# A change to a kernel

A Trainium2 kernel in raw Bass. Each change is traced through the code before it is run; then its result is given, and at the end why.

## The inputs

From the reference program:

~~~python
D_MODEL = 1024
BATCH = 1
SEQ = 256
DEPTH = 1
PLE_DIM = 256
MOBA_HEADS = 8
MOBA_HEAD_DIM = D_MODEL // 16
MOBA_WIDTH = MOBA_HEADS * MOBA_HEAD_DIM
MOBA_BLOCK = 256
MOBA_TOPK = 3
MOBA_Q_CHUNK = 64
RET_HEADS = 4
RET_HEAD_DIM = D_MODEL // 8
RET_WIDTH = RET_HEADS * RET_HEAD_DIM
RET_CHUNK = 256
MIX_WIDTH = MOBA_WIDTH + RET_WIDTH
IN_PROJ_WIDTH = 3 * MOBA_WIDTH + 4 * RET_WIDTH
SEQ_PAD_MULTIPLE = 256
D_FF = 2816
CONV_WIDTH = 3
RMS_EPS = 1e-6
GN_EPS = 1e-5
CHUNK = 64
EPS = 1e-6
ROPE_THETA = 10000.0
A_HEADS = 8
A_DK = 64
A_DV = 64
CONV_K = 4
B_HEADS = 8
B_KV_HEADS = 2
B_HD = 64
IDX_HEADS = 8
IDX_HD = 64
TOPK_MAX = 256
N_GROUPS = 4
EXPERTS_PER_GROUP = 4
N_EXPERTS = N_GROUPS * EXPERTS_PER_GROUP
TOPK_IN_GROUP = 2
D_EXPERT = 256
A_QK_W = A_HEADS * A_DK
A_V_W = A_HEADS * A_DV
B_Q_W = B_HEADS * B_HD
B_KV_W = B_KV_HEADS * B_HD
CONV_W = 2 * A_QK_W + A_V_W
D_IN = sum(n for _, n in IN_SPLITS)
_drawn_inputs = setup_inputs
def setup_inputs(seed=0):
    out = dict(first_inputs(seed))
    for name, value in second_inputs(seed + 1).items():
        if name != "x":
            out[name + "_2"] = value
    return out
def setup_inputs(seed=0):
    import zlib
    import numpy as np
    out = dict(_drawn_inputs(seed))
    spreads = {}
    factors = {'ret_norm': 3.156,
     'conv_b': 2.995,
     'ple_norm': 20.898,
     'b_gate_2': 8.0,
     'a_norm_g_2': 13.444,
     'b_router_group_2': 40.295,
     'b_router_expert_2': 20.314,
     'final_norm_g_2': 8.005,
     'norm2_g_2': 3.646}
    for name, (base, spread) in spreads.items():
        noise = np.random.default_rng([zlib.crc32(name.encode()), seed]).standard_normal(out[name].shape)
        drawn = base * np.exp(spread * noise) if base else spread * noise
        out[name] = jnp.asarray(drawn.astype(out[name].dtype))
    for name, factor in factors.items():
        out[name] = (out[name] * factor).astype(out[name].dtype)
    return out
~~~

## The kernel

This version passes the check below. Parts that the changes do not touch are left out, as marked.

~~~python
from contextlib import ExitStack
import numpy as np
import concourse.bass as bass
from concourse import mybir
from concourse.alu_op_type import AluOpType as ALU
F32 = mybir.dt.float32
F32R = mybir.dt.float32r
I32 = mybir.dt.int32
ACT = mybir.ActivationFunctionType
AX_X = mybir.AxisListType.X
P = 128
S = 256
NT = S // P
D = 1024
KD = D // P
HD = 64
# ... lines 17 to 21 left out
CHUNK = 64
N_EXPERTS = 16
TOPK = 64
QUARTER = 1024
# ... lines 26 to 34 left out
(B_RQ, B_RK, B_RV, B_MQ, B_MK, B_MV, B_RG, B_WOUT) = (0, 1, 2, 3, 4, 5, 6, 7)
# ... lines 36 to 40 left out
B_AZ = B_PLE_GATE + 2
B_IQ = B_AZ + 1
B_KV = B_IQ + 1
B_BQ = B_KV + 1
B_AQ = B_BQ + 1
# ... lines 46 to 78 left out
def weight_stream(a):
# ... lines 80 to 82 left out
    for first, width in ((base, ret), (0, moba)):
# ... lines 84 to 100 left out
    at = 0
# ... lines 102 to 125 left out
    for q, w in enumerate(qs):
        out[q // 2, :, (q % 2) * QUARTER:(q % 2 + 1) * QUARTER] = w
    small = np.concatenate([col["small"], col["i_w"]], axis=1)
    router = np.concatenate([a["w_router_group_2"][0], a["w_router_expert_2"][0]], axis=1)
    smalls = [w.reshape(KD, P, -1).transpose(1, 0, 2).reshape(P, -1) for w in (small, router)]
    return out, np.ascontiguousarray(np.concatenate(smalls, axis=1))
STAGES = ("scores", "square", "fourth", "eighth", "inverse", "far", "second", "third", "solve")
DELTA_SCALAR = {"decay": 2, "begin": 0, "scores": 0, "square": 1, "fourth": 1, "eighth": 1, "inverse": 0, "far": 1,
                "second": 0, "third": 0, "solve": 1, "old": 0, "new": 0}
DELTA_VECTOR = {"decay": 4, "begin": 2, "scores": 4, "square": 2, "fourth": 2, "eighth": 1, "inverse": 1, "far": 2,
                "second": 1, "third": 1, "solve": 1, "old": 3, "new": 2}
def delta_slots():
    first, second = [("decay", 0), ("begin", 0)], [("decay", 1), ("begin", 1)]
    first += [(stage, 0) for stage in STAGES]
    second += [(stage, 1) for stage in STAGES]
    for at, step in ((3, ("new", 0)), (5, ("old", 1)), (7, ("new", 1))):
# ... lines 142 to 148 stand in the diff
ATTENTION = 1536 + 4096 + 2 * KD * S
HEAD_TICK = 19
FIRST_TICK = 10
LATE_MASKS = 2
DELTA_SLOTS = delta_slots()
# ... lines 154 to 160 left out
    at, out = 0, {}
# ... lines 162 to 204 left out
def shape_constants():
# ... lines 206 to 212 left out
    decay = np.where(lag[None] >= 0, np.exp(log_g[:, None, None] * np.maximum(lag, 0)[None]), 0.0) * P ** -0.5
# ... lines 214 to 218 left out
    row, column = i[:, None] % CHUNK, np.arange(CHUNK)[None, :]
# ... lines 220 to 230 left out
def program(nc, weights, smalls, x_in, p_in, vec_in, rows, con_in, slot_in, sel_in, pos_in, out):
    ctx = ExitStack()
    with ctx:
        made = {}
        def sem(name):
            if name not in made:
                made[name] = ctx.enter_context(nc.semaphore(name))
            return made[name]
# ... lines 239 to 258 left out
        x3 = x_sb[:, :].rearrange("p (t n) -> p t n", t=NT)
        tok_at = nc.sbuf_base
        tok = sb("tok", NT * D)
        tok3 = tok[:, :].rearrange("p (t n) -> p t n", t=NT)
# ... lines 263 to 276 left out
        bank = [ctx.enter_context(nc.psum_tensor(f"bank{i}", [P, 512], F32)) for i in range(8)]
        ident = con[:, CON["ident"]]
        final_stat = stat[:, 32:42].rearrange("p (n t) -> p n t", t=NT)
# ... lines 280 to 286 left out
        dist, decay = con1[:, 0:S], con1[:, S:]
# ... lines 288 to 290 left out
        (conv, act, ple, _, norm_row) = carve(1536, 2 * 512, 2 * 512, NT * D, NT * 512, D)
# ... lines 292 to 297 left out
        (aq, ak, av, az, gates) = carve(1536, 1024, 1024, 1024, 1024, 2 * KD * S)
        aq, ak, av, gates = (a.rearrange("p (f s) -> p f s", s=S) for a in (aq, ak, av, gates))
# ... lines 300 to 317 left out
        delta = [[half_stream(t, g) for g in range(2)] for t in range(NT)]
        r_sb = [carve(at, 1024)[0].rearrange("p (h c) -> p h c", c=P) for at in (ATTENTION + 7168, 0)]
        k_dec = [carve(at, 512)[0].rearrange("p (h c) -> p h c", c=HD) for at in (ATTENTION + 8448, 1024)]
        (state,) = carve(ATTENTION + 8192, S)
        v_new, o_tmp = (carve(ATTENTION + 7168 + 512 * i, 512)[0].rearrange("p (g n) -> p g n", g=2) for i in range(2))
        w_t = [carve(ATTENTION + 3584 * t + 256, 512)[0].rearrange("p (m c) -> p m c", c=P) for t in range(NT)]
        g_upper, g_tri = ([carve(ATTENTION + 3584 * t + 1792 * i + 768, 512)[0].rearrange("p (h c) -> p h c", c=CHUNK)
                           for t in range(NT)] for i in range(2))
        for of, at, name in ((g_upper, 0, "g_upper_first"), (g_tri, 4 * PLE_CHUNKS * S, "g_tri_first")):
# ... lines 327 to 330 left out
        (_, _, _, _, e_act, selectors, comb, comb_t, route, slot_con, slot_route, logit_rows) = carve(0, TILES * D, TILES * D, NT * SLOTS, TILES * S, 1024, DENSE * P, NT * N_EXPERTS, S, 354, SLOT_CON_N,
                          200, S)
# ... lines 333 to 367 left out
        (norm_row2,) = carve(ARENA - D, D)
# ... lines 369 to 377 left out
        exp_g = sb("exp_g", NT * 24)[:, :].rearrange("p (t n) -> p t n", t=NT)
# ... lines 379 to 384 left out
        logits, keys, first, second, masked = (routes(64 * i, NT * n) for i, n in enumerate((20, 16, 16, 16, 16)))
# ... lines 386 to 393 left out
        def chunk_rows(c):
            return slice(CHUNK * (c % 2), CHUNK * (c % 2 + 1))
# ... lines 396 to 401 left out
        def _(sp):
            for t in range(NT):
                sp.dma_start(x3[:, t, :], x_in[t * P:(t + 1) * P, :]).then_inc(sem("x_loaded"), 16)
# ... lines 405 to 408 left out
            def load_constants():
                for dst, src in ((con[:, P:CON_KEPT], con_in[:, P:CON_KEPT]), (con1, con_in[:, CON_KEPT:]),
                                 (small_raw[:, :], smalls), (p_raw, p_in)):
                    sp.dma_start(dst, src).then_inc(sem("constants_loaded"), 16)
                sp.dma_start(turns.bitcast(I32), pos_in).then_inc(sem("positions_loaded"), 16)
            for part, name in enumerate(("first_loaded", "half_loaded0")):
                own = slice(part * QUARTER, (part + 1) * QUARTER)
                sp.dma_start(raw[:, own], weights[0, :, own]).then_inc(sem(name), 16)
            for half in range(1, 3):
                load_half(half, half)
            sp.wait_ge(sem("first_low_half"), 3)
            for half in range(3, 6):
                sp.wait_ge(sem("lo_done"), 2 * half - 4)
                if half == 4:
                    sp.wait_ge(sem("first_low_half"), 4)
# ... lines 424 to 426 left out
            with sp.Fori(1, N_HALVES // 3 - 1) as i:
                for slot in range(3):
                    sp.wait_ge(sem("lo_done"), i * 6 + 2 * slot + 2)
                    load_half(i * 3 + (3 + slot), slot)
            for half in range(N_HALVES - N_HALVES % 3, N_HALVES):
                sp.wait_ge(sem("lo_done"), 2 * half - 4)
                load_half(half, half % 3)
            for h in range(SLOT_HALVES):
                s, q = SLOT_ORDER[2 * h]
                tile, expert = EXPERT_TILES[s]
                if h < RING // 2:
                    sp.wait_ge(sem("lo_done"), N_QUARTERS + 2 * h - 4)
                elif h < RING // 2 + 2:
                    sp.wait_ge(sem("quarter_done"), 4 * (B_MOE + 2))
                elif h < SLOT_RING:
                    sp.wait_ge(sem("gathered"), KD + 2)
                else:
                    freed = 2 * (h - SLOT_RING) + 2
                    sp.wait_ge(sem("slot_lo_done"), split_count(freed))
                    if SLOT_ORDER[freed - 1][1] == WHOLE:
                        sp.wait_ge(sem("quarter_done"), N_QUARTERS + freed)
# ... lines 448 to 450 left out
                else:
                    if (expert, q) == (0, 0):
                        sp.wait_ge(sem("overflow_ready"), 1)
                        spare_group = sp.value_load(overflow_group[0:1, :], min_val=0, max_val=GROUPS - 1)
# ... lines 455 to 463 stand in the diff
                part = slice(r % RING * QUARTER + i * (QUARTER // 2), r % RING * QUARTER + (i + 1) * (QUARTER // 2))
                return nc.gpsimd.tensor_tensor(w_lo[:, part], raw[:, part], w_hi[:, part].bitcast(F32), ALU.subtract)
            def lo(n, r):
# ... lines 467 to 481 left out
        def _(act_e):
# ... lines 483 to 504 left out
            def prepare_root():
                act_e.wait_ge(sem("constants_made"), 1)
                nc.scalar.activation(eps[:, 2:3], eps[:, 0:1], ACT.Sqrt)
# ... lines 508 to 597 left out
            act_e.dma_start(norm_row, rows["final_norm"].partition_broadcast(P)).then_inc(sem("norm_row_loaded"), 16)
# ... lines 599 to 701 left out
            def turn_halves(u):
                act_e.wait_ge(sem("sines_made"), 2 * (u - 24))
                n = 768 if u == 26 else 1024
                for block in range(P // 32):
                    other = block ^ 1
                    act_e.dma_start(turned[u][32 * block:32 * block + 32, 0:n], unturned[32 * other:32 * other + 32, 0:n])\
                        .then_inc(sem("halves_turned"), 16)
            def conv2_first(n, dst, fs=range(4)):
                for f in fs:
                    act_e.wait_ge(sem("quarter_done"), 4 * (B_AQ + n) + f // 2 * 2 + 2)
# ... lines 712 to 737 left out
            def delta_stage(n, stage, t, g):
# ... lines 739 to 741 left out
                if DELTA_SCALAR[stage]:
                    act_e.wait_ge(sem(f"delta_ready{g}"), n + 1)
# ... lines 744 to 751 left out
                elif stage == "solve":
                    act_e.wait_ge(sem("w_made"), 4 * t + 3 + g)
                    own = slice(HD * g, HD * g + HD)
                    copy(w_t[t][own, :, :], bank_part(first, 0, P)[own, :, :])
            def delta_step(n, kind, t):
                if kind == "decay":
                    for g in range(2):
                        act_e.wait_ge(sem(f"delta_ready{g}"), n + 1)
# ... lines 760 to 776 left out
            for q in range(4 * B_IQ, 4 * B_WOUT2):
# ... lines 778 to 791 left out
                if tick == 8:
                    act_e.wait_ge(sem("quarter_done"), 4 * B_KV + 4)
# ... lines 794 to 855 left out
            act_e.dma_start(norm_row2, rows["final_norm_2"].partition_broadcast(P)).then_inc(sem("expert_constants"), 16)
# ... lines 857 to 866 left out
            for t in range(NT):
                act_e.wait_ge(sem("x_normed"), NT * len(NORMED) + t + 1)
                nc.scalar.activation(tok_hi[t], tok3[:, t, :], ACT.Copy).then_inc(sem("tok_hi_done"), 1)
# ... lines 870 to 919 left out
            for i, (s, q) in enumerate(SLOT_ORDER):
# ... lines 921 to 923 left out
                    y_first(s - 2)
                if q == 2 and s:
                    turned_copy(s - 1)
# ... lines 927 to 934 stand in the diff
                    of = slice(c * 512, (c + 1) * 512)
                    nc.scalar.activation(final_squares[:, t, of], x3[:, t, of], ACT.Square, scale=D ** -0.5,
                                         accum_out=final_stat[:, c, t:t + 1]).then_inc(sem("final_squares"), 1)
            act_e.wait_ge(sem("final_made"), 1)
            nc.scalar.activation(final_stat[:, 3, :], final_stat[:, 2, :], ACT.Sqrt).then_inc(sem("final_scalar"), 1)
            act_e.wait_ge(sem("final_made"), 2)
            nc.scalar.activation(tok3[:, 1, :], tok3[:, 1, :], ACT.Copy, scale=final_stat[:, 4, 1:2])\
                .then_inc(sem("final_scalar"), 1)
            act_e.wait_ge(sem("final_scalar"), 2)
            act_e.dma_start(out[P:2 * P, :], tok3[:, 1, :]).then_inc(sem("stored"), 16)
        @block.tensor
        def _(pe):
            mm = nc.tensor.matmul
            def three(dst, w, h, start, stop, weight_stationary, in_two=False):
                passes = ((0, 0), (0, 1), (1, 0)) if weight_stationary else ((0, 0), (1, 0), (0, 1))
                for n, (i, j) in enumerate(passes):
                    a, b = (w[i], h[j]) if weight_stationary else (h[j], w[i])
                    if in_two and n == 1:
                        for t in range(NT):
                            c = slice(t * P, (t + 1) * P)
                            mm(dst[:, c], a, b[:, c], start=False, stop=False, skip_group_check=True)
# ... lines 956 to 962 stand in the diff
                pe.wait_ge(sem("lo_done"), n + 1)
            def await_pair(u):
                if u >= 2:
# ... lines 966 to 1069 left out
            def pair_scores(n, q3, k3, kf):
# ... lines 1071 to 1073 left out
                for t in range(NT):
                    for odd in range(2):
                        own = slice(HD * odd, HD * odd + HD)
# ... lines 1077 to 1098 left out
            def ret_scores(h):
# ... lines 1100 to 1103 left out
                mm(s[:, S:384], rk[:, h, P:S], rq[:, h, P:S], start=True, stop=True).then_inc(sem("ret_scores"), 1)
            def ret_out(h):
# ... lines 1106 to 1113 left out
                mm(o[:, P:S], s[:, S:384], rv[:, 1, e], start=False, stop=True).then_inc(sem("ret_out"), 1)
# ... lines 1115 to 1166 left out
            def mix_turn(ks, stored=0):
                if stored:
                    pe.wait_ge(sem("head_stored"), stored)
# ... lines 1170 to 1180 left out
            for n, (c, f) in enumerate(WOUT_ORDER):
# ... lines 1182 to 1186 left out
                pe.wait_ge(sem("mix_lo_done"), 2 * f + 2)
# ... lines 1188 to 1292 left out
            def index_scores(x):
# ... lines 1294 to 1302 left out
                for h in heads:
                    odd, j = h % 2, (h - heads[0]) // 2
                    own = slice(HD * odd, HD * odd + HD)
# ... lines 1306 to 1309 left out
            def turn_values():
                pe.wait_ge(sem("values_read"), 1)
                for g in range(2):
                    pe.wait_ge(sem(f"delta_scalar{g}"), DELTA_SCALAR["decay"])
# ... lines 1314 to 1345 left out
            def second_middle(tick):
# ... lines 1347 to 1357 left out
                if tick == HEAD_TICK + HEAD_PAIRS + 2:
                    for g in range(2):
                        pe.wait_ge(sem(f"delta_scalar{g}"), delta_count(DELTA_SCALAR, DELTA_SLOTS[:1]))
# ... lines 1361 to 1383 left out
            def spread_roots(i):
                pe.wait_ge(sem("roots_widened"), 1)
                for f in range(2):
                    for t in range(NT):
                        of = roots_wide[:, t, (4 * i + 2 * f) * HD:(4 * i + 2 * f + 2) * HD]
                        ins = mm(bank[4 + i][:, f * S + t * P:f * S + (t + 1) * P], of, ident, start=True, stop=True)
                ins.then_inc(sem("roots_spread"), 1)
            def delta_await(n, groups, late=(0, 0)):
                for g in groups:
# ... lines 1393 to 1400 stand in the diff
                    delta_await(n, (0, 1))
                pe.wait_ge(sem("g_masked_ready"), 2 * (t + 1))
                for b, mask, x in ((6, "tri", g_upper[t]), (7, "upper", g_tri[t])):
                    for g in range(2):
                        ins = mm(bank[b][:, S * g:S * g + S], con[:, CON[mask]], x[:, g::2, :], start=True, stop=True)
                        if b == 7:
                            ins.then_inc(sem(f"delta_ready{g}"), 1)
            def delta_begin(n, t):
                pe.wait_ge(sem("k_normed"), 2)
                pe.wait_ge(sem("silu_done"), 6)
                for g, (dst, src) in enumerate(((bank[5], av), (bank[4], ak))):
# ... lines 1412 to 1423 stand in the diff
                        for c in range(2):
                            rows = chunk_rows(c)
                            ins = mm(bank[b][rows, column + m * w:column + (m + 1) * w], lhs[rows, m, :], rhs[rows, m, :],
# ... lines 1427 to 1440 stand in the diff
                    each(first, 0, fourth_t, d["square"])
                    ins = each(second, 0, d["square"], d["pair"])
                elif stage == "eighth":
                    each(first, 0, fourth_t, d["near"])
                    ins = each(second, 0, d["near"], inverse_t)
                elif stage == "inverse":
                    ins = each(second, 0, d["square"], inverse_t)
                elif stage == "far":
                    m_, m_t = (bank_part(first, 0, P)[:, :, i * CHUNK:(i + 1) * CHUNK] for i in range(2))
                    for dst, lhs, rhs in ((m_, inverse_t, d["far"]), (m_t, d["far"], inverse_t)):
                        for m in range(4):
                            for c in range(2):
                                rows = chunk_rows(c)
# ... lines 1454 to 1459 left out
                ins.then_inc(sem(f"delta_ready{g}"), 1)
            def delta_solve(n, t):
                delta_await(n, (0, 1))
                def keys(c):
                    rows = chunk_rows(c)
                    for m in range(4):
                        for g in range(2):
                            d, own = delta[t][g], slice(HD * g, HD * g + HD)
# ... lines 1468 to 1471 left out
                def values(g):
                    d = delta[t][g]
                    for m in range(4):
                        for c in range(2):
                            rows = chunk_rows(c)
                            ins = mm(bank_part(5 + 2 * g, 0, CHUNK)[rows, m, :], d["far"][rows, m, :], d["pair"][rows, m, 0:HD],
                                     start=True, stop=True)
                    ins.then_inc(sem(f"delta_ready{g}"), 1)
                keys(0)
                values(0)
# ... lines 1482 to 1492 stand in the diff
                                     lhs[own, m, l0:l0 + CHUNK], state[own, m * HD:(m + 1) * HD], start=True, stop=True)
                            if column and m == 3:
                                ins.then_inc(sem(f"delta_ready{g}"), 1)
            def new_values(n, c):
                t, rows = c // 2, chunk_rows(c)
                if c == 1:
                    delta_await(n, (0, 1))
                if c > 1:
# ... lines 1501 to 1524 stand in the diff
                elif kind == "begin":
                    delta_begin(n, of)
                elif kind == "old":
                    old_state(n, of)
                elif kind == "solve":
# ... lines 1530 to 1535 stand in the diff
            def beside(block_):
                first = 4 * (block_ - B_IQ)
                return {"beside": lambda f: second_beside(first + f)}
            def with_middle(block_):
                first = 4 * (block_ - B_IQ)
                return beside(block_) | {"middle": lambda f: second_middle(first + f)}
            feature_project(B_IQ, 25, middle=lambda f: small_turn() if f == 0 else None)
# ... lines 1543 to 1554 left out
            for i in range(2):
                for f in range(4):
# ... lines 1557 to 1564 left out
                    if f == 0:
                        pe.wait_ge(sem("mix_lo_done"), 12 + 4 * i)
# ... lines 1567 to 1637 left out
            def gather_groups(ks):
                for k in ks:
                    if k >= 4:
                        pe.wait_ge(sem("slot_h_lo"), k // 2 * 2 - 2)
                    gather(bank[4 + k % 4][:, :], k, slice(0, GROUPS * P)).then_inc(sem("gathered"), 1)
# ... lines 1643 to 1762 left out
        def _(dve):
# ... lines 1764 to 1769 left out
            def rsqrt(y, root, v_, done=None, count=1):
# ... lines 1771 to 1774 left out
                if done:
                    ins.then_inc(sem(done), 1)
# ... lines 1777 to 1891 left out
                ins.then_inc(sem("mix_lo_done"), 1)
# ... lines 1893 to 2050 left out
            def double_norm():
# ... lines 2052 to 2054 left out
                V.tensor_scalar(tok3[:, 0, :], ple3[:, 0, :], tile_stat[:, 0, 10:11], None, ALU.mult).then_inc(sem("x_normed"), 1)
# ... lines 2056 to 2067 left out
            def first_out(t):
                V.tensor_scalar(x3[:, t, :], ple3[:, t, :], tile_stat[:, t, 11:12], None, ALU.mult).then_inc(sem("first_out"), 1)
# ... lines 2070 to 2081 left out
            def spread(column, n):
                return column.unsqueeze(2).broadcast_to([column.shape[0], column.shape[1], n])
# ... lines 2084 to 2103 left out
            def rope_sines(u):
                if u > 25:
                    dve.wait_ge(sem("halves_turned"), 16 * (P // 32) * (u - 25))
                for i in range(2):
                    plain, before_turn, _, sines, _ = rope_part(u, i)
                    dve.wait_ge(sem("quarter_done"), 4 * (B_IQ + u - 25) + 2 * i + 2)
# ... lines 2110 to 2112 left out
            def rope_cosines(u):
                for i in range(2):
                    plain, _, _, _, cosines = rope_part(u, i)
                    V.tensor_tensor(plain, plain, cosines, ALU.mult).then_inc(sem("cosines_made"), 1)
            def rope(u, x):
                dve.wait_ge(sem("halves_turned"), 16 * (P // 32) * (u - 24))
                for i in range(2):
                    plain, _, after_turn, _, _ = rope_part(u, i)
# ... lines 2121 to 2166 left out
            def choose_keys():
                tiles = [(chosen[t], best[:, 8 * t:8 * t + 8]) for t in range(NT)]
                rounds = [0]
                def step(make):
# ... lines 2171 to 2185 left out
            def delta_masks(t):
                dve.wait_ge(sem("small_made"), 3)
                for dst, mask in ((g_upper[t], "upper_c"), (g_tri[t], "tri_c")):
                    V.tensor_tensor(dst, each_of(con[:, CON[mask]], HEADS), spread(decay_g[:, t, :], CHUNK), ALU.mult)\
                        .then_inc(sem("g_masked_ready"), 1)
# ... lines 2191 to 2224 left out
            def second_decay(n, t, b):
                for g in range(2):
                    dve.wait_ge(sem(f"delta_scalar{g}"), delta_count(DELTA_SCALAR, DELTA_SLOTS[:n + 1]) + 6 - b)
                for g in range(2):
                    d, done, of = delta[t][g], sem(f"delta_vector{g}"), bank_part(b, S * g, CHUNK)
                    for name, mask in ((("far", "far_c"), ("near", "near_c")), (("qk_t", "tri_c"), ("near_t", "near_tc")))[b - 6]:
                        V.tensor_tensor(d[name], of, each_of(con[:, CON[mask]], 4), ALU.mult).then_inc(done, 1)
            def delta_decay(n, t):
                if t:
                    return second_decay(n, t, 7)
                for g in range(2):
                    d, done = delta[t][g], sem(f"delta_vector{g}")
                    dve.wait_ge(sem(f"delta_scalar{g}"), delta_count(DELTA_SCALAR, DELTA_SLOTS[:n + 1]))
                    for name, of, mask in (("far", "near", "far_c"), ("qk_t", "near_t", "tri_c"), ("near", "near", "near_c"),
                                           ("near_t", "near_t", "near_tc")):
                        V.tensor_tensor(d[name], first_decay[of][:, 4 * g:4 * g + 4, :], each_of(con[:, CON[mask]], 4), ALU.mult)\
                            .then_inc(done, 1)
            def delta_begin(n, t):
# ... lines 2243 to 2245 left out
                dve.wait_ge(sem("delta_ready0"), n + 1)
                V.tensor_tensor(r_sb[t][:, :, 0:HD], val, spread(beta_half[:, t, :], HD), ALU.mult)\
                    .then_inc(sem("delta_vector0"), 1)
# ... lines 2249 to 2259 stand in the diff
                fourth_t, inverse_t = d["pair"][:, :, 0:CHUNK], d["pair"][:, :, CHUNK:P]
                dve.wait_ge(sem(f"delta_ready{g}"), n + 1)
                def made(ins):
# ... lines 2263 to 2269 stand in the diff
                    made(V.tensor_tensor(d["qk_t"], high, d["qk_t"], ALU.mult))
                elif stage == "square":
                    made(V.tensor_copy(fourth_t, low))
                    made(V.tensor_tensor(inverse_t, each_of(con[:, CON["ident_c"]], 4), d["near_t"], ALU.subtract))
                elif stage == "fourth":
                    made(V.tensor_copy(fourth_t, whole[:, :, 0:CHUNK]))
                    made(V.tensor_tensor(inverse_t, whole[:, :, CHUNK:P], inverse_t, ALU.add))
                elif stage in ("eighth", "inverse"):
                    made(V.tensor_tensor(inverse_t, low, inverse_t, ALU.add))
                elif stage == "far":
                    m_, m_t = (bank_part(4 + 2 * g, 0, P)[:, :, i * CHUNK:(i + 1) * CHUNK] for i in range(2))
                    made(V.tensor_copy(d["m_both"][:, :, 0:CHUNK], m_))
                    made(V.tensor_tensor(d["m_both"][:, :, CHUNK:P], each_of(con[:, CON["ident_c"]], 4), m_t, ALU.subtract))
                elif stage in ("second", "third"):
                    made(V.tensor_tensor(d["square" if stage == "second" else "far"], each_of(con[:, CON["ident_c"]], 4), low,
                                         ALU.subtract))
                else:
# ... lines 2287 to 2292 stand in the diff
                for g, own, done, cross in groups:
# ... lines 2294 to 2302 stand in the diff
                        last = spread(exp_g[own, t, 16 + 4 * (c % 2):20 + 4 * (c % 2)], HD)
                        V.tensor_tensor(x, x, last, ALU.mult).then_inc(done, 1)
            def new_state(n, c):
                t, rows = c // 2, chunk_rows(c)
                if c >= 2:
                    for g in range(2):
                        dve.wait_ge(sem(f"delta_vector{g}"), delta_count(DELTA_VECTOR, DELTA_SLOTS[:n]))
                for g in range(2):
                    own = slice(HD * g, HD * g + HD)
                    dve.wait_ge(sem(f"delta_ready{g}"), n + 1)
                    x, fresh = four(state[own, 0:S]), four(bank[5 + 2 * g][own, S:512])
                    if c == 0:
# ... lines 2315 to 2328 stand in the diff
                for n in (2 * pairs - 4, 2 * pairs - 3):
                    if n >= 0:
                        store_head(HEADS + n, 512 + HD * n)
# ... lines 2332 to 2353 left out
            norm_k(0)
            norm_k(1)
            silu2(2, av)
# ... lines 2357 to 2363 stand in the diff
                if kind == "decay":
                    delta_decay(n, of)
                elif kind == "begin":
                    delta_begin(n, of)
                elif kind == "old":
                    old_state(n, of)
                elif kind == "new":
                    new_state(n, of)
# ... lines 2372 to 2377 stand in the diff
                at = 8 * (1 - i) + 2 * f
                x = gates[:, at:at + 2, :]
                V.scalar_tensor_tensor(x, x, 1.0, pair(u)[f % 2][:, :].rearrange("p (f s) -> p f s", s=S),
# ... lines 2381 to 2384 left out
            for g in range(2):
                dve.wait_ge(sem(f"delta_vector{g}"), delta_count(DELTA_VECTOR, DELTA_SLOTS))
# ... lines 2387 to 2401 left out
            for t in range(NT):
                o = tok3[:, t, 0:512].rearrange("p (h c) -> p h c", c=HD)
                V.tensor_tensor(o, o, spread(o_roots[:, 8 * t:8 * t + 8], HD), ALU.mult).then_inc(sem("o_gated"), 1)
# ... lines 2405 to 2428 left out
            for t in range(NT):
                V.tensor_scalar(tok3[:, t, :], x3[:, t, :], stat[:, 4 + t:5 + t], None, ALU.mult).then_inc(sem("x_normed"), 1)
# ... lines 2431 to 2454 left out
            V.tensor_tensor(group_exp, glog, spread(group_max, 4), ALU.subtract).then_inc(sem("choice_in_ready"), 1)
# ... lines 2456 to 2462 left out
            for t in range(NT):
                dve.wait_ge(sem("tok_hi_done"), t + 1)
                dve.wait_ge(sem("norm_turned"), 20)
                V.tensor_tensor(tok_lo[t], tok3[:, t, :], tok_hi[t].bitcast(F32), ALU.subtract).then_inc(sem("tok_lo_done"), 1)
# ... lines 2467 to 2600 left out
            def final_add(t, c):
                dve.wait_ge(sem("scattered"), NT * c + t + 1)
                part = x3[:, t, c * 512:(c + 1) * 512]
                V.tensor_tensor(part, (bank[0], bank[6], bank[7], bank[1])[2 * t + c][:, :], part, ALU.add)\
                    .then_inc(sem("x_summed"), 1)
            def final_gain(t, c):
# ... lines 2607 to 2627 stand in the diff
    a = {name: np.asarray(value) for name, value in a.items()}
    weights, smalls = weight_stream(a)
    sel = np.zeros((N_EXPERTS, DENSE, P), np.float32)
# ... lines 2631 to 2648 left out
    rows = {name: ap[name] for name in ("final_norm", "final_norm_2")}
# ... lines 2650 to 2653 left out
~~~

## The check

Each version is built for the chip and then run in the instruction-level simulator with its race detector on. The run must end, and the outputs must be finite and agree with the reference within bounds. A version can fail by a data race, a semaphore race, a deadlock, NaN or inf, wrong values, a read of memory that it has not written, or a refusal by the build. The simulator fills memory that was never written with NaN and refuses most reads of bytes that still belong to an earlier tile.

## Change 1, to the kernel above

~~~diff
--- before.py
+++ after.py
@@ -142,7 +142,7 @@
         second.insert(at, step)
     return first + second + [("old", 2), ("new", 2), ("old", 3), ("new", 3)]
 def delta_count(table, slots):
-    short = sum(step in slots for step in (("old", 3), ("new", 3)))
+    short = sum(step in slots for step in (("old", 2), ("new", 3)))
     return sum(table[kind] for kind, _ in slots) - (short if table is DELTA_VECTOR else 0)
 NORMED = (3,)
 ROOT_ROWS = (0, 1, 4,)
@@ -455,9 +455,11 @@
                     at = spare_group * (3 * GROUP_EXPERTS) + at
                 src = weights[bass.ds(at, 1), :, :].rearrange("a p n -> (a p) n")
                 sp.dma_start(slot_raw(h), src).then_inc(sem(f"slot_loaded{h % SLOT_RING}"), 16)
-            sp.wait_ge(sem("final_made"), 3)
-            sp.dma_start(out[0:P, :], tok3[:, 0, :]).then_inc(sem("stored"), 16)
-            sp.wait_ge(sem("stored"), 16 * NT)
+            for c in range(2):
+                of = slice(c * 512, (c + 1) * 512)
+                sp.wait_ge(sem("final_made"), 3 + c)
+                sp.dma_start(out[0:P, of], tok3[:, 0, of]).then_inc(sem("stored"), 16)
+            sp.wait_ge(sem("stored"), 16 * 3)
         @block.gpsimd
         def _(pool):
             def lo_half(r, i):
@@ -927,8 +929,8 @@
                 if (s, q) == SLOT_ORDER[-2]:
                     turned_copy(s)
                 slot_hi_quarter(i + LEAD)
+            prepare_root()
             y_first(len(EXPERT_TILES) - 1)
-            prepare_root()
             for c in range(2):
                 for t in range(NT):
                     act_e.wait_ge(sem("x_summed"), 8 + NT * c + t + 1)
@@ -956,7 +958,7 @@
                     else:
                         ins = mm(dst, a, b, start=start and n == 0, stop=stop and n == 2, skip_group_check=True)
                 return ins
-            IN_TWO = (2, 4 * B_MQ + 2, 4 * B_IQ + 1, 4 * B_KV + 1, 4 * B_AQ + 2)
+            IN_TWO = (2, 4 * B_RK + 1, 4 * B_BQ + 1, 4 * B_MQ + 2, 4 * B_IQ + 1, 4 * B_KV + 1, 4 * B_AQ + 2)
             def quarter(q):
                 return w_hi[:, ring(q)], w_lo[:, ring(q)]
             def await_quarter(n):
@@ -1393,8 +1395,6 @@
                     pe.wait_ge(sem(f"delta_scalar{g}"), delta_count(DELTA_SCALAR, DELTA_SLOTS[:n]))
                     pe.wait_ge(sem(f"delta_vector{g}"), delta_count(DELTA_VECTOR, DELTA_SLOTS[:n]) - late[g])
             def unread(n, stage, t):
-                if stage == "scores":
-                    return tuple(1 + g + LATE_MASKS * t for g in range(2))
                 return (1, 1) if stage == "fourth" and DELTA_SLOTS[n - 1][0] == "old" else (0, 0)
             def delta_decay(n, t):
                 if n:
@@ -1412,12 +1412,24 @@
                     for f in range(4):
                         ins = nc.tensor.transpose(dst[:, f * P:(f + 1) * P], src[:, f, t * P:(t + 1) * P], ident)
                     ins.then_inc(sem(f"delta_ready{g}"), 1)
+            def delta_scores(n, t):
+                delta_await(n, (0, 1), tuple(1 + g + LATE_MASKS * t for g in range(2)))
+                pe.wait_ge(sem("mix_lo_done"), 12)
+                for column, other in ((0, ak), (S, aq)):
+                    for m in range(4):
+                        for turn in range(2):
+                            for g in range(2):
+                                c = (turn + g) % 2
+                                own = slice(HD * g, HD * g + HD)
+                                chunk = slice(t * P + c * CHUNK, t * P + (c + 1) * CHUNK)
+                                ins = mm(bank[5 + 2 * g][chunk_rows(c), column + m * CHUNK:column + (m + 1) * CHUNK],
+                                         ak[own, m, chunk], other[own, m, chunk], start=True, stop=True)
+                                if column and m == 3 and turn:
+                                    ins.then_inc(sem(f"delta_ready{g}"), 1)
             def delta_stage(n, stage, t, g):
                 d, first, second = delta[t][g], 4 + 2 * g, 5 + 2 * g
                 at = HD * g
-                delta_await(n, (0, 1) if stage == "scores" else (g,), unread(n, stage, t))
-                if stage == "scores":
-                    pe.wait_ge(sem("mix_lo_done"), 12)
+                delta_await(n, (g,), unread(n, stage, t))
                 def each(b, column, lhs, rhs):
                     w = rhs.shape[2]
                     for m in range(4):
@@ -1427,14 +1439,7 @@
                                      start=True, stop=True)
                     return ins
                 fourth_t, inverse_t = d["pair"][:, :, 0:CHUNK], d["pair"][:, :, CHUNK:P]
-                if stage == "scores":
-                    for column, other in ((0, ak), (S, aq)):
-                        for m in range(4):
-                            for c in range(2):
-                                chunk = slice(t * P + c * CHUNK, t * P + (c + 1) * CHUNK)
-                                ins = mm(bank[second][chunk_rows(c), column + m * CHUNK:column + (m + 1) * CHUNK],
-                                         ak[at:at + HD, m, chunk], other[at:at + HD, m, chunk], start=True, stop=True)
-                elif stage == "square":
+                if stage == "square":
                     each(first, 0, d["near_t"], d["near"])
                     ins = each(second, 0, d["near"], d["near_t"])
                 elif stage == "fourth":
@@ -1482,11 +1487,19 @@
                 pe.wait_ge(sem("w_made"), 4 * t + 2)
                 keys(1)
                 values(1)
+            def chunk_value(c, g, m):
+                return v_new[chunk_rows(c), g, m * HD:(m + 1) * HD] if c else delta[0][g]["u"][chunk_rows(0), m, :]
+            def chunk_out(c, g, m):
+                rows = chunk_rows(c)
+                return mm(bank[5 + 2 * g][rows, m * HD:(m + 1) * HD], delta[c // 2][g]["qk_t"][rows, m, :],
+                          chunk_value(c, g, m), start=True, stop=True)
             def old_state(n, c):
                 t, rows = c // 2, chunk_rows(c)
                 delta_await(n, (0, 1), (1, 1) if c == 3 else (0, 0))
-                for column, lhs, l0 in ((0, w_t[t], rows.start), (S, aq, t * P + rows.start)):
+                for i, (column, lhs, l0) in enumerate(((0, w_t[t], rows.start), (S, aq, t * P + rows.start))):
                     for m in range(4):
+                        if c == 3:
+                            chunk_out(2, i, m)
                         for g in range(2):
                             own = slice(HD * g, HD * g + HD)
                             ins = mm(bank[4 + 2 * g][rows, column + m * HD:column + (m + 1) * HD],
@@ -1501,24 +1514,24 @@
                     for g in range(2):
                         pe.wait_ge(sem(f"delta_scalar{g}"), delta_count(DELTA_SCALAR, DELTA_SLOTS[:n]))
                         pe.wait_ge(sem(f"delta_vector{g}"), delta_count(DELTA_VECTOR, DELTA_SLOTS[:n - 1]) + 1)
-                def value(g, m):
-                    return v_new[rows, g, m * HD:(m + 1) * HD] if c else delta[0][g]["u"][rows, m, :]
                 def fresh(g, m):
-                    mm(bank[5 + 2 * g][HD * g:HD * g + HD, S + m * HD:S + (m + 1) * HD], k_dec[t][rows, 2 * m + g, :],
-                       value(g, m), start=True, stop=True)
-                if c:
+                    return mm(bank[5 + 2 * g][HD * g:HD * g + HD, S + m * HD:S + (m + 1) * HD],
+                              k_dec[t][rows, 2 * m + g, :], chunk_value(c, g, m), start=True, stop=True)
+                if c in (1, 2):
                     for m in range(4):
                         for g in range(2):
-                            fresh(g, m)
-                for g in range(2):
-                    if c == 0:
-                        delta_await(n, (g,))
+                            ins = fresh(g, m)
+                            if c == 2 and m == 3:
+                                ins.then_inc(sem(f"delta_ready{g}"), 1)
+                if c != 2:
+                    for g in range(2):
+                        if c == 0:
+                            delta_await(n, (g,), (1, 1))
+                            for m in range(4):
+                                fresh(g, m)
                         for m in range(4):
-                            fresh(g, m)
-                    for m in range(4):
-                        ins = mm(bank[5 + 2 * g][rows, m * HD:(m + 1) * HD], delta[t][g]["qk_t"][rows, m, :], value(g, m),
-                                 start=True, stop=True)
-                    ins.then_inc(sem(f"delta_ready{g}"), 1)
+                            ins = chunk_out(c, g, m)
+                        ins.then_inc(sem(f"delta_ready{g}"), 1)
             def delta_step(n, kind, of):
                 if kind == "decay":
                     delta_decay(n, of)
@@ -1530,6 +1543,8 @@
                     delta_solve(n, of)
                 elif kind == "new":
                     new_values(n, of)
+                elif kind == "scores":
+                    delta_scores(n, of)
                 else:
                     for g in range(2):
                         delta_stage(n, kind, of, g)
@@ -2249,11 +2264,15 @@
                 dve.wait_ge(sem("delta_ready1"), n + 1)
                 V.tensor_tensor(r_sb[t][:, :, HD:P], k, spread(exp_g[:, t, 0:8], HD), ALU.mult)\
                     .then_inc(sem("delta_vector1"), 1)
+                if not t:
+                    decayed_keys(t)
+                if t:
+                    second_decay(n - 1, t, 6)
+            def decayed_keys(t):
+                k = bank[4][:, :].rearrange("p (h c) -> p h c", c=HD)
                 for g in range(2):
                     V.tensor_tensor(k_dec[t][:, g::2, :], k[:, g::2, :], spread(exp_g[:, t, 8 + g:16:2], HD), ALU.mult)\
                         .then_inc(sem(f"delta_vector{g}"), 1)
-                if t:
-                    second_decay(n - 1, t, 6)
             def delta_stage(n, stage, t, g):
                 d, b = delta[t][g], 5 + 2 * g
                 low, high, whole = bank_part(b, 0, CHUNK), bank_part(b, S, CHUNK), bank_part(b, 0, P)
@@ -2263,7 +2282,7 @@
                     ins.then_inc(sem(f"delta_vector{g}"), 1)
                 if stage == "scores":
                     if t:
-                        dve.wait_ge(sem(f"delta_vector{g}"), delta_count(DELTA_VECTOR, DELTA_SLOTS[:n]))
+                        dve.wait_ge(sem(f"delta_vector{g}"), delta_count(DELTA_VECTOR, DELTA_SLOTS[:n]) - 1)
                     made(V.tensor_tensor(d["near"], low, d["near"], ALU.mult))
                     made(V.tensor_tensor(d["near_t"], low, d["near_t"], ALU.mult))
                     made(V.tensor_tensor(d["far"], low, d["far"], ALU.mult))
@@ -2287,6 +2306,21 @@
                     made(V.tensor_copy(d["u"], low))
             def four(x):
                 return x.rearrange("p (m c) -> p m c", c=HD)
+            def old_out(c):
+                t, rows = c // 2, chunk_rows(c)
+                for g in range(2):
+                    V.tensor_tensor(four(o_tmp[rows, g, :]), four(bank[4 + 2 * g][rows, S:512]),
+                                    spread(exp_g[rows, t, g:8:2], HD), ALU.mult).then_inc(sem(f"delta_vector{g}"), 1)
+            def chunk_out(c):
+                rows = chunk_rows(c)
+                for g in range(2):
+                    o = tok3[rows, c // 2, 0:512].rearrange("p (m two c) -> p m two c", two=2, c=HD)[:, :, g, :]
+                    inside = four(bank[5 + 2 * g][rows, 0:S])
+                    if c == 0:
+                        ins = V.tensor_copy(o, inside)
+                    else:
+                        ins = V.tensor_tensor(o, inside, four(o_tmp[rows, g, :]), ALU.add)
+                    ins.then_inc(sem(f"delta_vector{g}"), 1)
             def old_state(n, c):
                 t, rows = c // 2, chunk_rows(c)
                 groups = [(g, slice(HD * g, HD * g + HD), sem(f"delta_vector{g}"), bank[4 + 2 * g]) for g in range(2)]
@@ -2294,9 +2328,12 @@
                     dve.wait_ge(sem(f"delta_ready{g}"), n + 1)
                     V.tensor_tensor(four(v_new[rows, g, :]), delta[t][g]["u"][rows, :, :], four(cross[rows, 0:S]),
                                     ALU.subtract).then_inc(done, 1)
-                for g, own, done, cross in groups:
-                    V.tensor_tensor(four(o_tmp[rows, g, :]), four(cross[rows, S:512]), spread(exp_g[rows, t, g:8:2], HD),
-                                    ALU.mult).then_inc(done, 1)
+                if c != 2:
+                    old_out(c)
+                if c == 3:
+                    for g in range(2):
+                        dve.wait_ge(sem(f"delta_vector{g}"), delta_count(DELTA_VECTOR, DELTA_SLOTS[:n]))
+                    chunk_out(2)
                 if c < 3:
                     for g, own, done, cross in groups:
                         x = four(state[own, 0:S])
@@ -2315,14 +2352,10 @@
                         V.tensor_copy(x, fresh).then_inc(sem(f"delta_vector{g}"), 1)
                     elif c < 3:
                         V.tensor_tensor(x, x, fresh, ALU.add).then_inc(sem(f"delta_vector{g}"), 1)
-                for g in range(2):
-                    o = tok3[rows, t, 0:512].rearrange("p (m two c) -> p m two c", two=2, c=HD)[:, :, g, :]
-                    inside = four(bank[5 + 2 * g][rows, 0:S])
-                    if c == 0:
-                        ins = V.tensor_copy(o, inside)
-                    else:
-                        ins = V.tensor_tensor(o, inside, four(o_tmp[rows, g, :]), ALU.add)
-                    ins.then_inc(sem(f"delta_vector{g}"), 1)
+                if c == 2:
+                    old_out(2)
+                else:
+                    chunk_out(c)
             for pairs in range(HEAD_PAIRS + 2):
                 if pairs == HEAD_PAIRS + 1:
                     widen_roots()
@@ -2357,7 +2390,6 @@
             for k in range(4, 8):
                 mix_lo(k, 4 + k, hi=mix2_hi, lo=mix2_lo)
             delta_begin(1, 0)
-            delta_masks(1)
             for n, (kind, of) in enumerate(DELTA_SLOTS):
                 if n < 2:
                     continue
@@ -2372,6 +2404,10 @@
                 else:
                     for g in range(2):
                         delta_stage(n, kind, of, g)
+                    if (kind, of) == ("scores", 1):
+                        decayed_keys(of)
+                    if (kind, of) == ("third", 0):
+                        delta_masks(1)
             def project(i, f):
                 u = 35 + 2 * i + f // 2
                 dve.wait_ge(sem("quarter_done"), 4 * (B_PROJ + i) + f + 1)
@@ -2607,21 +2643,21 @@
                 dve.wait_ge(sem("x_summed"), 8 + NT * c + t + 1)
                 of = slice(c * 512, (c + 1) * 512)
                 return V.tensor_tensor(tok3[:, t, of], x3[:, t, of], norm_row2[:, of], ALU.mult)
-            for t in range(NT):
-                final_add(t, 0)
+            for c in range(2):
+                for t in range(NT):
+                    final_add(t, c)
             dve.wait_ge(sem("expert_constants"), 48)
-            for t in range(NT):
-                final_gain(t, 0)
-            for t in range(NT):
-                final_add(t, 1)
-            final_gain(0, 1)
+            final_gain(1, 0)
             dve.wait_ge(sem("final_squares"), 2 * NT)
             V.scalar_tensor_tensor(final_stat[:, 2, :], final_stat[:, 0, :], RMS_EPS, final_stat[:, 1, :], ALU.add, ALU.add)\
                 .then_inc(sem("final_made"), 1)
             link(final_gain(1, 1))
             dve.wait_ge(sem("final_scalar"), 1)
             rsqrt(final_stat[:, 4, :], final_stat[:, 3, :], final_stat[:, 2, :], "final_made", 2)
-            V.tensor_scalar(tok3[:, 0, :], tok3[:, 0, :], final_stat[:, 4, 0:1], None, ALU.mult).then_inc(sem("final_made"), 1)
+            for c in range(2):
+                of = slice(c * 512, (c + 1) * 512)
+                V.scalar_tensor_tensor(tok3[:, 0, of], x3[:, 0, of], final_stat[:, 4, 0:1], norm_row2[:, of],
+                                       ALU.mult, ALU.mult).then_inc(sem("final_made"), 1)
 def kernel(**a):
     from concourse import bacc
     from concourse.bass_utils import run_bass_kernel_spmd
~~~

### Trace

1. The hunks in order.
 - `delta_count`: the short steps become ("old", 2) and ("new", 3).
 - SP tail: two half-row stores on `final_made` 3 and 4, with `stored` awaited at 48.
 - ACT: `prepare_root()` moves before the last `y_first`.
 - `IN_TWO` gains `4 * B_RK + 1` and `4 * B_BQ + 1`.
 - PE `unread` loses "scores". `delta_scores` is new and interleaves both groups into banks 5 and 7.
 - PE `chunk_value`/`chunk_out` are new. `old_state` for c=3 also issues `chunk_out(2, i, m)` into banks 5/7. `new_values` is reworked.
 - DVE `decayed_keys(1)` moves after scores 1 and reads bank 4 late. The scores self-wait drops by 1.
 - DVE `old_out`/`chunk_out`: the o_tmp of chunk 2 moves to new 2, and its output to old 3.
 - `delta_masks(1)` moves after ("third", 0).
 - Final: the adds go first, and tile 0 gets fused `scalar_tensor_tensor` halves.

2. Slot numbering. The first list is n=0..10 (decay0, begin0, scores0 ... solve0). The inserts at 3, 5 and 7 give 11 decay1, 12 begin1, 13 scores1, 14 new0, 15 square1, 16 old1, 17 fourth1, 18 new1, 19..24 eighth1..solve1. Then come 25 old2, 26 new2, 27 old3, 28 new3.

3. Do the vector increments match the table, per group?
 - old1: v_new, o_tmp, state = 3.
 - old2: v_new, state = 2, where the table's 3 is cut by `short`.
 - new2: state add and old_out = 2.
 - old3: v_new, old_out, chunk_out(2) = 3.
 - new3: chunk_out(3) = 1, short.
 - new0 and new1: 2 each.
 The totals agree, so the final `delta_count(DELTA_VECTOR, DELTA_SLOTS)` is reached exactly.

4. Scores1 and the late k_dec. Let base be the count of `DELTA_SLOTS[:11]`. DVE increments per group are decay +2 (bank 7), begin +1, second_decay of bank 6 +2, scores +4, k_dec +1.
 - The DVE scores wait is base+6-1 = base+5, and 2+1+2 = 5 is already issued, so it does not hang.
 - PE `delta_scores` waits for base+6-3 = base+3 on group 0 and base+6-4 = base+2 on group 1. That means the bank-5 value read and both groups' bank-7 mask reads are done.
 - For n=2 the values are 5 and 4: bank 5 has been read, and the masks are done.

5. Can bank 4 be overwritten before `decayed_keys(1)` reads it? Its next writer is square1 (n=15), which writes `first` = 4 for g=0. It waits `delta_vector0` at the full count of slots[:15], including new0, and new0's g0 increments come after both k_dec instructions on DVE. The Trainium skill's ScalarE/VectorE/GpSimdE queues are strict FIFO, and its account of DRAIN has the next VectorE op start only when the pipe is empty, so the g=1 read has ended too. k_dec[1] is first read at n=26, behind the count of slots[:25]. Closed.

6. New0 uses `delta_await(n, (g,), (1, 1))`. Count of slots[:14] minus 1 leaves only k_dec outstanding, which reads bank 4. The matmuls write banks 5 and 7, whose last reads are that group's scores, already counted. Their operands are k_dec[0], `u` and `qk_t` of tile 0. Closed.

7. `delta_scores` loops. Turn 0 is g0 c0, g1 c1; turn 1 is g0 c1, g1 c0. Bank 5 only receives row tile 0 and bank 7 only row tile 64, so two row tiles never write one bank. Each region is a single start/stop matmul. The increment test `column and m == 3 and turn` fires once per g, on that group's last matmul. Matmuls complete in program order, so the increment covers all earlier ones. The `mix_lo_done` wait of 12 is kept. `delta_step` dispatches "scores" to it once.

8. Old2 and new2. PE old2 writes banks 4/6 rows 0:64 and signals 26. DVE writes v_new rows 0:64 and decays the state. PE new2 waits count(slots[:25])+1, hence v_new, writes only `fresh` into columns 256:512 of banks 5/7, and increments on m=3 once per group. DVE new2 self-waits count(slots[:26]), adds the state, then runs `old_out(2)` on banks 4/6, rows 0:64. Nothing has overwritten those rows.

9. Old3 against the pending `old_out(2)`. PE waits count(slots[:27])-1: both state adds are done, while `old_out(2)` may still be reading banks 4/6. Is that a conflict? PE writes `rows` = 64:128 there and DVE reads 0:64. The bytes are disjoint and the quadrants differ (2, 3 against 0, 1). The Trainium skill's PSUM page says different quadrants of one bank run clean. No bank conflict follows.

10. `chunk_out(2, i, m)`: i=0 covers g0 and i=1 covers g1, with m 0..3, so all eight blocks appear. Their destination is banks 5/7 rows 0:64, columns 0:256. The latest bank-5/7 reads are the state adds, which were awaited for both groups. The operand v_new rows 0:64 was written in old2, and old3's DVE writes rows 64:128. The `delta_ready` increments sit at i=1, m=3, after the last `chunk_out(2, 1, 3)`, so DVE's wait for 28 covers it. The added matmuls use row tile 0 alone in banks 5/7. The old-state matmuls use row tile 0 for bank 4 and 64 for bank 6, so no bank gets two row tiles.

11. DVE old3 waits count(slots[:27]) before `chunk_out(2)`, so o_tmp rows 0:64 are complete. old_out(3) writes rows 64:128. PE new3 waits count(slots[:27])+1, which is v_new for chunk 3, then writes banks 5/7 rows 64:128 while DVE may read rows 0:64 of the same banks. The quadrants differ again. DVE new3 waits count(slots[:28]) and `delta_ready` 29, so o_tmp rows 64:128 are ready. The removed chunk-3 `fresh` had no reader, because the state is only updated for c<3.

12. New1 has c in (1, 2): `fresh` without an increment, then `chunk_out(1)` with one increment per group. Fourth1's lateness of 1 still skips only the state product, which DVE issues last in old1.

13. `delta_masks(1)`: PE decay1 (n=11) waits `g_masked_ready` 4, which DVE supplies after third0 (n=9) and before solve0. PE third0 needs nothing from it, so there is no cycle. The mask area used to be occupied from an earlier point until decay1, so writing it later meets no new live data.

14. `IN_TWO`: the split pass uses `start=False` on two 128-column halves of a 256-wide destination. The call sites for the two new quarters are left out. The split itself keeps the same operands and sums.

15. Final part. `x_summed` goes 9, 10, 11, 12 in c, t order. final_gain(1, 0) waits 10 and final_gain(1, 1) waits 12, so the fused reads of x3 tile 0 come after every add. norm_row2 is behind `expert_constants` 48. `final_made` goes 1, 2 (rsqrt), 3, 4; SP waits 3 and 4 for the matching halves, and ACT still waits 2. Three stores give 48. The rsqrt result is read as a scalar by the immediately following V instruction both before and after the change; V's handling of that is left out, and the distance is not shortened. x3 × stat × norm_row2 equals the old product.

16. `prepare_root` earlier writes only `eps[:, 2:3]` on ACT, so it changes table timing, not values.

17. Weighing. No count, operand or ordering fault appears. The riskiest new access is `old_out(2)` reading banks 4/6 while PE old3 writes them; it closes on `rows` 0:64 against 64:128 under the quadrant rule. The remaining doubt is the unseen `IN_TWO` users and the strictness of the bank check. The forecast is a pass.

Verdict before the run: it passes the check (chance of passing: 77 in 100).

### Result

The version passed the check.

## Why change 1 passed

A near version failed with a data race:

~~~text
PsumBankConflict: PSUM bank conflict (core 0): PE WRITE(bank4) and the earlier DVE READ(bank4) both use PSUM bank 4, partitions 0-31, and nothing orders them: the earlier instruction is DVE instruction #560 and engine PE is only synchronized with DVE instructions through #559.
Prior Instruction I-8583 : DVE TensorTensor out=[dt.float32@work_set+18240:[[18688, 128], [128, 4], [1, 64]]] in=[dt.float32@bank4_set+64:[[512, 128], [128, 4], [1, 64]], dt.float32@exp_g_set+9:[[48, 128], [2, 4], [0, 64]]] op=AluOpType.mult  update:S[delta_vector1]++1
[cut]
~~~

From that version to this one (the hunks that bear on the fault; 9 others are left out):

~~~diff
--- before.py
+++ after.py
@@ -133,6 +133,6 @@
 DELTA_SCALAR = {"decay": 2, "begin": 0, "scores": 0, "square": 1, "fourth": 1, "eighth": 1, "inverse": 0, "far": 1,
                 "second": 0, "third": 0, "solve": 1, "old": 0, "new": 0}
-DELTA_VECTOR = {"decay": 4, "begin": 1, "scores": 5, "square": 2, "fourth": 2, "eighth": 1, "inverse": 1, "far": 2,
-                "second": 1, "third": 1, "solve": 1, "old": 4, "new": 1}
+DELTA_VECTOR = {"decay": 4, "begin": 2, "scores": 4, "square": 2, "fourth": 2, "eighth": 1, "inverse": 1, "far": 2,
+                "second": 1, "third": 1, "solve": 1, "old": 3, "new": 2}
 def delta_slots():
     first, second = [("decay", 0), ("begin", 0)], [("decay", 1), ("begin", 1)]
@@ -2262,4 +2265,6 @@
                 V.tensor_tensor(r_sb[t][:, :, HD:P], k, spread(exp_g[:, t, 0:8], HD), ALU.mult)\
                     .then_inc(sem("delta_vector1"), 1)
+                if not t:
+                    decayed_keys(t)
                 if t:
                     second_decay(n - 1, t, 6)
@@ -2391,5 +2405,5 @@
                     for g in range(2):
                         delta_stage(n, kind, of, g)
-                    if kind == "scores":
+                    if (kind, of) == ("scores", 1):
                         decayed_keys(of)
                     if (kind, of) == ("third", 0):
~~~

The easiest break is the late bank-4 read in `decayed_keys`. Its g=1 product increments only `delta_vector1`, while "square" for g=0 writes bank 4 behind `delta_await(n, (g,), ...)`, which waits on `delta_scalar0` and `delta_vector0` but not on `delta_vector1`.

In the near version `if kind == "scores":` postponed these products for tile 0 as well. Its #560 reads `bank4_set+64` with `exp_g_set+9`, which is t=0, g=1, and updates `delta_vector1`. The PE instruction is not named in the part of the message shown; the likely writer is square 0, the first stage to write bank 4 afterwards. There the wait is 4+1+5 = 10 on `delta_vector0`, which the g=0 product (likely #559) completes. That matches "only synchronized with DVE instructions through #559".

Here `if not t: decayed_keys(t)` issues tile 0's products inside begin. Square 0 waits 4+2+4 = 10, and the last of those is a scores product queued after both key products. For tile 1, `("scores", 1)` keeps the late read. ("new", 0) stands before ("square", 1), and its two group-0 increments follow both reads on the DVE queue.

The rule comes from the message: an unordered PE write and DVE read of one bank and quadrant conflict. The PSUM page agrees. This pass says nothing about a chip.

The trace in hindsight. The forecast was right. Step 5 decided it: square 1 waits through new 0, whose group-0 increments follow both late reads. It traced tile 1 only; tile 0, where the near version failed, went unexamined, though its key products stay in begin.

Step 5 is false in "the next VectorE op start only when the pipe is empty": the Trainium skill's VectorE page adds that a next op that is not held starts earlier. The increments' queue order still supports the conclusion.

The other counts recompute correctly. Step 13's "meets no new live data" follows, since the passing version already held the masks there until decay 1; it did not check that `decay_g` still stands at the later point. Steps 14 and 15 rested on left-out `IN_TWO` users and `V`, and step 15's "equals the old product" holds only up to rounding, since the two factors changed order. The pass settles these doubts, and step 17's doubt about the strictness of the bank check, for the checker only.

To carry over. When a PSUM read is moved later and signals one of several per-group semaphores, check that the next access to that bank and quadrant by another engine is ordered behind the read, for example by a wait on a count that the read itself or some later compute instruction in the reader's queue supplies, separately for each tile whose slot order differs.
